# A change to a kernel

A Trainium2 kernel in Tile. Each change is traced through the code before it is run; then its result is given, and at the end why.

## The inputs

From the reference program:

~~~python
D_MODEL = 2048
BATCH = 1
SEQ = 256
DEPTH = 1
CHUNK = 64
CONV_WIDTH = 1024
CONV_K = 3
HG_HEADS = 8
HG_DK = 128
HG_DV = 128
HG_WIDTH = HG_HEADS * HG_DK
HG_CHUNK = 16
ATT_HEADS = 8
ATT_DH = 128
ATT_WIDTH = ATT_HEADS * ATT_DH
ATT_LEFT_CHUNKS = 8
BAND = ATT_LEFT_CHUNKS + 1
MAX_REL_DIST = 256
D_FF = 4 * D_MODEL
PLE_DIM = 256
N_BRANCH = 3
EPS = 1e-6
LB_FLOOR = 1e-30
MASK_VALUE = -1e30
IN_COLS = 3 * CONV_WIDTH + 4 * HG_WIDTH + 3 * ATT_WIDTH + N_BRANCH * D_MODEL
kernel_name = "hybrid_gated_conv_hgrn2_chunkattn_encoder"
_drawn_inputs = setup_inputs
def setup_inputs(seed: int = 0) -> dict:
    key = jax.random.key(seed)
    ks = jax.random.split(key, 20)
    f32 = jnp.float32
    def nrm(k, shape, scale):
        return jax.random.normal(k, shape, f32) * scale
    return {
        "x": nrm(ks[0], (BATCH, SEQ, D_MODEL), 1.0),
        "p": nrm(ks[1], (DEPTH, BATCH, SEQ, PLE_DIM), 1.0),
        "w_in": nrm(ks[2], (DEPTH, D_MODEL, IN_COLS), D_MODEL ** -0.5),
        "conv_w": nrm(ks[3], (DEPTH, CONV_K, CONV_WIDTH), CONV_K ** -0.5),
        "hg_lb_logits": nrm(ks[4], (DEPTH, HG_WIDTH), 0.5),
        "hg_norm_g": 1.0 + nrm(ks[5], (DEPTH, HG_DV), 0.02),
        "att_rel_bias": nrm(ks[6], (DEPTH, ATT_HEADS, 2 * MAX_REL_DIST + 1), 0.2),
        "w_branch": nrm(ks[7], (DEPTH, N_BRANCH, CONV_WIDTH, D_MODEL), CONV_WIDTH ** -0.5),
        "w_o": nrm(ks[8], (DEPTH, D_MODEL, D_MODEL), D_MODEL ** -0.5),
        "w_ff1": nrm(ks[9], (DEPTH, D_MODEL, D_FF), D_MODEL ** -0.5),
        "w_ff2": nrm(ks[10], (DEPTH, D_FF, D_MODEL), D_FF ** -0.5),
        "w_ple_in": nrm(ks[11], (DEPTH, PLE_DIM, D_MODEL), PLE_DIM ** -0.5),
        "w_ple_gate": nrm(ks[12], (DEPTH, D_MODEL, D_MODEL), D_MODEL ** -0.5),
        "g_mix": 1.0 + nrm(ks[13], (DEPTH, D_MODEL), 0.02),
        "g_ff": 1.0 + nrm(ks[14], (DEPTH, D_MODEL), 0.02),
        "g_ple": 1.0 + nrm(ks[15], (DEPTH, D_MODEL), 0.02),
        "g_final": 1.0 + nrm(ks[16], (D_MODEL,), 0.02),
    }
def setup_inputs(seed=0):
    import zlib
    import numpy as np
    out = dict(_drawn_inputs(seed))
    spreads = {}
    factors = {'hg_norm_g': 8.0, 'att_rel_bias': 4.234, 'g_ff': 3.489, 'g_ple': 8.0, 'g_final': 2.904}
    for name, (base, spread) in spreads.items():
        noise = np.random.default_rng([zlib.crc32(name.encode()), seed]).standard_normal(out[name].shape)
        drawn = base * np.exp(spread * noise) if base else spread * noise
        out[name] = __import__('jax').numpy.asarray(drawn.astype(out[name].dtype))
    for name, factor in factors.items():
        out[name] = (out[name] * factor).astype(out[name].dtype)
    return out
~~~

## The kernel

This version passes the check below.

~~~python
from contextlib import ExitStack
import concourse.bass as bass
import concourse.tile as tile
from concourse import mybir
from concourse._compat import with_exitstack
F32 = mybir.dt.float32
F32R = mybir.dt.float32r
U32 = mybir.dt.uint32
AF = mybir.ActivationFunctionType
ALU = mybir.AluOpType
AX = mybir.AxisListType
P = 128
T = 256
D = 2048
NK = D // P
CW = 1024
DFF = 8192
PLE = 256
EPS = 1e-6
LB_FLOOR = 1e-30
MASK = -1e30
MAX_REL = 256
GH = 4
NFG = 4
FT = DFF // P // NFG
WARM = 8
NORM_AT = 5
NC = D // 512
TURN_AT = 2
HALF = D // 2
GATES = ((1, "hg"), (2, "at"), (0, "cv"))
SEVEN = (1, 2, 4, 6)
SEVEN_FF = (2, 3, 5)
C_CB, C_CC, C_CH, C_HQ, C_HF, C_HI, C_HG, C_AQ, C_AK, C_AV = [1024 * i for i in range(10)]
C_GA, C_GB, C_GC = 10240, 12288, 14336
def units():
    def tile_a(name, row, col, n):
        return [("a", name, row + 1024 * j, col) for j in range(n)]
    def tile_b(name, col, row=0, n=8):
        return [("b", name, row + 256 * j, col) for j in range(n)]
    def half_b(name, col, row=0, n=8, seven=()):
        for g in range(n):
            r = row + 256 * g
            if g in seven:
                yield "c", name, (r, col), (r, col + 512)
                yield "c", name, (r + P, col + 512), (r + P, col)
            else:
                yield "b", name, r, col
                yield "b", name, r, col + 512
    out = []
    for g in range(2):
        out += tile_b("w_in", C_HI + 512 * g)
        out += tile_b("w_in", C_HG + 512 * g)
        for h in range(4 * g, 4 * g + 4):
            for c in (C_HQ, C_HF):
                out += tile_a("w_in", 0, c + P * h, 2)
        for h in range(4 * g, 4 * g + 4):
            for c in (C_AQ, C_AK):
                out += tile_a("w_in", 0, c + P * h, 2)
        out += tile_b("w_in", C_AV + 512 * g)
    for h in range(2):
        out += half_b("w_branch", HALF * h, GATES[0][0] * CW, 4)
    for j, _ in GATES:
        for h in range(2):
            out += half_b("w_in", (C_GA, C_GB, C_GC)[j] + HALF * h, seven=SEVEN)
            if j == GATES[0][0]:
                for i in range(4 * h, 4 * h + 4):
                    for c in (C_CC, C_CH, C_CB):
                        out += tile_a("w_in", 0, c + P * i, 2)
            else:
                out += half_b("w_branch", HALF * h, j * CW, 4)
    for c in range(NC):
        out += tile_b("w_o", 512 * c)
    for c in range(NC):
        out += tile_b("w_ple_in", 512 * c, 0, 1)
    for f in range(NFG):
        for h in range(2):
            out += half_b("w_ff1", f * 2048 + HALF * h, seven=SEVEN_FF)
        for h in range(2):
            out += half_b("w_ff2", HALF * h, f * 2048, seven=SEVEN_FF)
    for c in range(NC):
        out += tile_b("w_ple_gate", 512 * c)
    return out
@with_exitstack
def encoder_kernel(ctx: ExitStack, tc: tile.TileContext, xT, xtok, pT, wst, gains, gfin, convw, lblog,
                   normg, relb, out):
    nc = tc.nc
    V, S, G, PE = nc.vector, nc.scalar, nc.gpsimd, nc.tensor
    cst = ctx.enter_context(tc.tile_pool(name="cst", bufs=1))
    wp = ctx.enter_context(tc.tile_pool(name="wp", bufs=5))
    big = ctx.enter_context(tc.tile_pool(name="big", bufs=1))
    ev = ctx.enter_context(tc.tile_pool(name="ev", bufs=6))
    PS = bass.MemoryType.PSUM
    acc = tc.alloc_tile_pool(name="acc", bufs=4, space=PS, reuse_waits="tile")
    bgp = tc.alloc_tile_pool(name="bgp", bufs=2, space=PS, reuse_waits="tile")
    class Banks:
        def __init__(self, pool, name):
            self.pool, self.name = pool, name
        def tile(self, shape, dtype, name):
            return self.pool.tile(shape, dtype, name=self.name, tag="bank")
    def tt(out_, a, b, op):
        V.tensor_tensor(out_, a, b, op=op)
    gn = cst.tile([P, 3, NK], F32, name="gn")
    zeros = cst.tile([P, P], F32, name="zeros")
    V.memset(zeros, 0.0)
    wz = bgp.tile([P, 512], F32, name="bg")
    for _ in range(WARM):
        PE.matmul(wz[:, 0:P], zeros, zeros, start=True, stop=True)
    warm = cst.tile([P, 2], F32, name="warm")
    V.memset(warm, 1.0)
    S.activation(warm[:, 0:1], warm[:, 1:2], AF.Copy)
    g_mix, g_ff, g_ple = (gn[:, j, :] for j in range(3))
    xr = big.tile([P, NK, T], F32, name="xr", tag="b16", bufs=2)
    class Stream:
        def __init__(self):
            self.n = 0
            self.raw = None
        def whole(self):
            assert self.n % 2 == 0 and self.n >= 8
            raw = wp.tile([P, 2, 1024], F32, name="raw", bufs=3)
            nc.sync.dma_start(raw, wst[self.n // 2].rearrange("p (a b) -> p a b", a=2))
            self.n += 2
            return raw.rearrange("p a b -> p (a b)")
        def unit(self, hi=None, lo=None, adds=False):
            r, half = divmod(self.n, 2)
            if half == 0:
                self.raw = wp.tile([P, 2, 1024], F32, name="raw", bufs=3)
                if r == 0:
                    for k in range(4):
                        a, b = divmod(k, 2)
                        w = slice(512 * b, 512 * b + 512)
                        nc.sync.dma_start(self.raw[:, a, w], wst[0, :, 512 * k:512 * k + 512])
                        if k == 0:
                            nc.sync.dma_start(gn, gains)
                        load_x(k, 1)
                elif r < 4:
                    for j in range(2):
                        load_x(4 * r + 2 * j, 2)
                        nc.sync.dma_start(self.raw[:, j, :], wst[r, :, 1024 * j:1024 * j + 1024])
                else:
                    nc.sync.dma_start(self.raw, wst[r].rearrange("p (a b) -> p a b", a=2))
            self.n += 1
            raw = self.raw[:, half, :]
            if hi is None:
                hi = wp.tile([P, 1024], F32R, name="hi")
            if lo is None:
                lo = wp.tile([P, 1024], F32R, name="lo")
            if adds:
                assert r >= 4
                S.activation(lo, raw, AF.Copy, scale=-1.0)
                G.dma_start(lo, raw, accum_op=ALU.add)
                S.activation(hi, raw, AF.Copy)
                return hi, lo
            m = 2 if r < 4 else 1
            for j in range(m):
                w = slice(1024 // m * j, 1024 // m * (j + 1))
                if r < 4:
                    k = 4 * r + 2 * half + j
                    split(XN[:, k, :], xr[:, k, :], g_mix[:, k:k + 1])
                S.activation(hi[:, w], raw[:, w], AF.Copy)
                tt(lo[:, w], raw[:, w], hi[:, w].bitcast(F32), ALU.subtract)
            return hi, lo
    XN = big.tile([P, NK, 512], F32R, name="XN", tag="b32")
    def load_x(k, n):
        nc.sync.dma_start(xr[:, k:k + n, :], xT[:, k:k + n, :])
    def split(dst, src, gain=None):
        if gain is None:
            S.activation(dst[:, 0:T], src, AF.Copy)
            tt(dst[:, T:2 * T], src, dst[:, 0:T].bitcast(F32), ALU.subtract)
        else:
            S.activation(dst[:, 0:T], src, AF.Copy, scale=gain)
            V.scalar_tensor_tensor(dst[:, T:2 * T], src, gain, dst[:, 0:T].bitcast(F32),
                                   op0=ALU.mult, op1=ALU.subtract)
    def wide(name="wide"):
        return ev.tile([P, 512], F32, name=name, tag="w2")
    def narrow(name):
        return wide(name)[:, 0:T]
    stream = Stream()
    nxt = stream.unit
    def mm_a(ps, unit, x, k0, nk=8, first=False, last=False, w0=0):
        hi, lo = unit
        for j in range(nk):
            w = slice(w0 + P * j, w0 + P * j + P)
            k = k0 + j
            PE.matmul(ps, hi[:, w], x[:, k, :], start=first and j == 0, stop=False,
                      skip_group_check=True)
            PE.matmul(ps[:, 0:T], lo[:, w], x[:, k, 0:T], start=False, stop=last and j == nk - 1,
                      skip_group_check=True)
    def joined(ps):
        t = narrow("t")
        S.activation(t, ps[:, T:2 * T], AF.Copy)
        s = narrow("s")
        tt(s, ps[:, 0:T], t, ALU.add)
        return s
    def prod_a(x, n=2):
        ps = acc.tile([P, 512], F32, name="ps")
        for j in range(n):
            mm_a(ps, nxt(), x, 8 * j, first=j == 0, last=j == n - 1)
            if j < n - 1:
                step()
        return joined(ps)
    side = []
    def step():
        for it in side[:]:
            if next(it, StopIteration) is StopIteration:
                side.remove(it)
    def mm_b(ps, unit, x, k0, t, first=False, last=False, part=slice(0, 512)):
        hi, lo = unit
        ps = ps[:, part]
        for j in range(2):
            w = slice(512 * j + part.start, 512 * j + part.stop)
            xh, xl = block(x, k0 + j, t)
            PE.matmul(ps, xh, hi[:, w], start=first and j == 0, stop=False)
            PE.matmul(ps, xh, lo[:, w], start=False, stop=False)
            PE.matmul(ps, xl, hi[:, w], start=False, stop=last and j == 1)
    def prod_t(x, n=8):
        ps = [acc.tile([P, 512], F32, name="ps") for _ in range(2)]
        for u in range(n):
            unit = nxt()
            for t in range(2):
                mm_b(ps[t], unit, x, 2 * u, t, first=u == 0, last=u == n - 1)
            step()
        return ps
    def mm3(ps, x, w, first=False, last=False):
        PE.matmul(ps, x[0], w[0], start=first, stop=False)
        PE.matmul(ps, x[0], w[1], start=False, stop=False)
        PE.matmul(ps, x[1], w[0], start=False, stop=last)
    def block(x, k, t):
        if isinstance(x, list):
            x, k = x[k // 8], k % 8
        return x[:, k, P * t:P * t + P], x[:, k, T + P * t:T + P * t + P]
    def split_w(w, n):
        hi = wp.tile([P, 1024], F32R, name="hi")
        lo = wp.tile([P, 1024], F32R, name="lo")
        S.activation(hi[:, 0:n], w, AF.Copy)
        tt(lo[:, 0:n], w, hi[:, 0:n].bitcast(F32), ALU.subtract)
        return [(hi[:, a:a + 512], lo[:, a:a + 512]) for a in range(0, n, 512)]
    def seven(c, y, x, k, xs, first, last):
        raw = stream.whole()
        b11, = split_w(raw[:, 0:512], 512)
        mm3(y[0], block(x, k, 0), b11, first, last)
        t13 = twp.tile([P, 1024], F32, name="tw", bufs=2)
        tt(t13, raw[:, 512:1536], raw[:, 0:1024], ALU.subtract)
        b22, b21 = split_w(raw[:, 1024:2048], 1024)
        mm3(c[1], (xs[:, 3, :], xs[:, 7, :]), b22)
        mm3(c[0], block(x, k + 1, 0), b21)
        t24 = twp.tile([P, 1024], F32, name="tw", bufs=2)
        tt(t24[:, 0:512], raw[:, 1024:1536], t13[:, 0:512], ALU.subtract)
        tt(t24[:, 512:1024], raw[:, 1536:2048], t24[:, 0:512], ALU.subtract)
        t1, t3 = split_w(t13, 1024)
        mm3(y[1], (xs[:, 0, :], xs[:, 4, :]), t1, first, last)
        mm3(y[3], (xs[:, 2, :], xs[:, 6, :]), t3, first, last)
        t2, t4 = split_w(t24, 1024)
        mm3(y[2], (xs[:, 1, :], xs[:, 5, :]), t2, first, last)
        mm3(c[2], block(x, k + 1, 1), t4)
    def forms(xs, a):
        f = ev.tile([P, 4, P], F32, name="f", tag="w2")
        tt(f[:, 0, :], a[:, 0, P:T], a[:, 1, P:T], ALU.add)
        tt(f[:, 1, :], f[:, 0, :], a[:, 0, 0:P], ALU.subtract)
        tt(f[:, 2, :], a[:, 0, 0:P], a[:, 0, P:T], ALU.subtract)
        tt(f[:, 3, :], a[:, 1, 0:P], f[:, 1, :], ALU.subtract)
        S.activation(xs[:, 0:4, :], f, AF.Copy)
        tt(xs[:, 4:8, :], f, xs[:, 0:4, :].bitcast(F32), ALU.subtract)
    def prod_h(x, n=8, xs={}, adds=False, into=None):
        c = [acc.tile([P, 512], F32, name="ps") for _ in range(4)]
        y = o = None
        for g in range(n):
            if g in xs:
                if y is None:
                    y = [acc.tile([P, 512], F32, name="ps") for _ in range(4)]
                seven(c, y, x, 2 * g, xs[g], g == min(xs), g == max(xs))
                step()
                continue
            for h in range(2):
                unit = nxt(adds=adds and h == 0)
                for t in range(2):
                    mm_b(c[2 * t + h], unit, x, 2 * g, t, first=g == 0, last=g == n - 1)
                step()
            if xs and g > max(xs) and o is None:
                o = [wide("o") for _ in range(4)]
                S.activation(o[0], y[0], AF.Copy)
                tt(o[1], y[2], o[0], ALU.add)
                tt(o[2], y[3], o[1], ALU.add)
                tt(o[1], y[1], o[1], ALU.add)
                tt(o[3], y[1], o[2], ALU.add)
                if into:
                    for i in range(4):
                        tt(into[i], into[i], o[i], ALU.add)
                    o = into
        if not xs:
            return c
        for i in range(4):
            tt(o[i], c[i], o[i], ALU.add)
        return o
    def prod_b(x, dst, swish=False):
        ps = prod_t(x)
        def evacuate():
            yield
            yield
            for t in range(2):
                r = rcol[:, t:t + 1]
                if swish:
                    S.activation(dst[:, t, :], ps[t], AF.Sigmoid, scale=r)
                    V.scalar_tensor_tensor(dst[:, t, :], ps[t], r, dst[:, t, :], op0=ALU.mult,
                                           op1=ALU.mult)
                else:
                    S.activation(dst[:, t, :], ps[t], AF.Copy, scale=r)
        side.append(evacuate())
    def turn(src, c, put, at=TURN_AT):
        for _ in range(at):
            yield
        for q in range(2):
            pt = bgp.tile([P, 2, T], F32, name="bg")
            for b in range(2):
                for t in range(2):
                    PE.transpose(pt[:, b, P * t:P * t + P],
                                 src[t][:, P * (2 * q + b):P * (2 * q + b) + P], ident)
            put(4 * c + 2 * q, pt)
    ident = cst.tile([P, P], F32, name="ident")
    ones_d = cst.tile([P, P], F32, name="ones_d")
    mask1 = cst.tile([P, 64], F32, name="mask1")
    masks = {H: cst.tile([P, 3, 32 // H], F32, name=f"mask{H}") for H in (2, 8, 32)}
    epst = cst.tile([P, 1], F32, name="epst")
    G.memset(ones_d, 1.0 / D)
    G.memset(epst, EPS)
    G.memset(ident, 1.0)
    G.affine_select(out=ident, in_=ident, compare_op=ALU.is_equal, fill=0.0, base=0,
                    pattern=[[-1, P]], channel_multiplier=1)
    def block_mask(m, step, lo, n):
        count = m.shape[1]
        G.memset(m, 1.0)
        G.affine_select(out=m, in_=m, compare_op=ALU.is_ge, fill=0.0, base=-lo,
                        pattern=[[-step, count]], channel_multiplier=1)
        G.affine_select(out=m, in_=m, compare_op=ALU.is_ge, fill=0.0, base=lo + n - 1,
                        pattern=[[step, count]], channel_multiplier=-1)
    block_mask(mask1, 2, 0, 1)
    for H, m in masks.items():
        for j in range(3):
            block_mask(m[:, j, :], 4 * H, j * H, H)
    rstd = cst.tile([P, T], F32, name="rstd")
    rcol = cst.tile([P, 2], F32, name="rcol")
    def norm1():
        for _ in range(NORM_AT):
            yield
        a = p1.tile([P, 4, T], F32, name="sq4", tag="aq")
        S.activation(a, xr[:, 0:4, :], AF.Square)
        for r in range(1, 4):
            yield
            b = p1.tile([P, 4, T], F32, name="sq4", tag=("ak", "av")[r % 2])
            S.activation(b, xr[:, 4 * r:4 * r + 4, :], AF.Square)
            tt(a, a, b, ALU.add)
        tt(a[:, 0:2], a[:, 0:2], a[:, 2:4], ALU.add)
        tt(a[:, 0], a[:, 0], a[:, 1], ALU.add)
        S.activation(rstd, mean_square(a[:, 0]), AF.Sqrt, bias=epst)
        V.reciprocal(rstd, rstd)
        yield
        pc = bgp.tile([P, 512], F32, name="bg")
        for t in range(2):
            PE.matmul(pc[:, t:t + 1], rstd[:, P * t:P * t + P], ones_d[:, 0:1], start=True, stop=True)
        S.activation(rcol, pc[:, 0:2], AF.Copy, scale=float(D // P))
    def mean_square(ss):
        pr = bgp.tile([P, 512], F32, name="bg")
        PE.matmul(pr[:, 0:T], ones_d, ss, start=True, stop=True)
        return pr[:, 0:T]
    yhg = big.tile([P, 8, 512], F32R, name="yhg", tag="b16", bufs=2)
    yat = big.tile([P, 8, 512], F32R, name="yat", tag="b16", bufs=2)
    p1 = tc.alloc_tile_pool(name="p1", bufs=1, reuse_waits="tile")
    def scaled(dst):
        tt(dst, prod_a(XN), rstd, ALU.mult)
        step()
    cw = cst.tile([P, 3, 8], F32, name="cw")
    lbl = cst.tile([P, 8], F32, name="lbl")
    ng = cst.tile([P, 1], F32, name="ng")
    lb = cst.tile([P, 8], F32, name="lb")
    le = cst.tile([P, 8], F32, name="le")
    lr = cst.tile([P, 8], F32, name="lr")
    lbf = cst.tile([P, 8], F32, name="lbf")
    oml = cst.tile([P, 8], F32, name="oml")
    def small_inputs():
        nc.sync.dma_start(cw, convw)
        nc.sync.dma_start(lbl, lblog)
        nc.sync.dma_start(ng, normg)
        tt(lb, lbl, lbl, ALU.subtract)
        S.activation(le, lb, AF.Exp)
        V.reciprocal(lr, le)
        tt(le, le, lr, ALU.mult)
        tt(lb, le, le, ALU.subtract)
        V.tensor_scalar(lbf, lb, LB_FLOOR, None, op0=ALU.max)
        V.tensor_scalar(oml, lb, -1.0, 1.0, op0=ALU.mult, op1=ALU.add)
    def hgrn(g, W, q, f, k, sg, v):
        n8 = 2 * GH
        AT = p1.tile([P, n8, P], F32, name="AT")
        X = p1.tile([P, GH, P], F32, name="X")
        G.memset(AT, 0.0)
        qa, ka, fa = (a.rearrange("p h t -> p (h t)") for a in (q, k, f))
        Wt = W.rearrange("p (h t) c -> p h t c", t=2)
        def scores(t):
            pl = bgp.tile([P, GH, T], F32, name="pl", bufs=1)
            for h in range(GH):
                PE.matmul(pl[:, h, 0:192], k[:, h, P * t:P * t + P], W[:, 2 * h + t, :],
                          start=True, stop=True)
            return pl, AT[:, GH * t:GH * t + GH, :]
        q2, k2, f2 = (a.rearrange("p (n two) -> p n two", two=2) for a in (qa, ka, fa))
        tt(q.rearrange("p h (t c) -> p h t c", t=2), Wt[:, :, :, 0:P],
           f.rearrange("p h (t c) -> p h t c", t=2), ALU.mult)
        S.activation(W[:, :, P:192], q2[:, :, 1].rearrange("p (c n) -> p c n", n=64), AF.Copy)
        yield
        yield
        id_b = ident.bitcast(U32)[:, None, :].to_broadcast([P, GH, P])
        m_b = mask1.bitcast(U32)[:, None, :].to_broadcast([P, GH, 64])
        for t in range(2):
            pl, at = scores(t)
            V.copy_predicated(at, id_b, pl[:, :, 0:P])
            V.copy_predicated(at.rearrange("p h (n two) -> p h n two", two=2)[:, :, :, 1], m_b,
                              pl[:, :, P:192])
            if t == 0:
                yield
        tt(q2[:, :, 1], q2[:, :, 1], f2[:, :, 0], ALU.mult)
        tt(k2[:, :, 0], k2[:, :, 0], f2[:, :, 1], ALU.mult)
        tot = p1.tile([P, GH * T // 2], F32, name="tot2")
        tt(tot, f2[:, :, 0], f2[:, :, 1], ALU.mult)
        for H in (2, 8, 32):
            n, nb = GH * T // (4 * H), 32 // H
            q4, k4 = (a.rearrange("p (n j i) -> p n j i", j=4, i=H) for a in (qa, ka))
            W6 = W.rearrange("p c (b j i) -> p (c b) j i", j=6, i=H)
            t4 = tot.rearrange("p (n j) -> p n j", j=4)
            def over(a, m):
                return a.to_broadcast([P, a.shape[1], m, H])
            S.activation(W6[:, :, 0:2, :], q4[:, :, 1:3, :], AF.Copy)
            S.activation(W6[:, :, 3, :], q4[:, :, 3, :], AF.Copy)
            tt(W6[:, :, 2::3, :], q4[:, :, 2:4, :], over(t4[:, :, 1:3, None], 2), ALU.mult)
            tt(W6[:, :, 4, :], W6[:, :, 5, :], t4[:, :, 1:2].to_broadcast([P, n, H]), ALU.mult)
            if H < 32:
                u = p1.tile([P, n, 2], F32, name=f"u{H}")
                nt = p1.tile([P, n], F32, name=f"tot{4 * H}")
                tt(u[:, :, 1], t4[:, :, 2], t4[:, :, 3], ALU.mult)
                tt(u[:, :, 0], t4[:, :, 1], u[:, :, 1], ALU.mult)
                tt(nt, t4[:, :, 0], u[:, :, 0], ALU.mult)
            else:
                u = p1.tile([P, n, 2], F32, name=f"u{H}")
                tt(u[:, :, 1], t4[:, :, 2], t4[:, :, 3], ALU.mult)
                tt(u[:, :, 0], t4[:, :, 1], u[:, :, 1], ALU.mult)
            yield
            yield
            mk = masks[H].bitcast(U32)
            for t in range(2):
                pl, at = scores(t)
                a4 = at.rearrange("p h (b j i) -> p h b j i", j=4, i=H)
                p6 = pl[:, :, 0:192].rearrange("p h (b j i) -> p h b j i", j=6, i=H)
                for j, (tq, sk) in enumerate(((1, 0), (2, 1), (2, 0), (3, 2), (3, 0), (3, 1))):
                    m = mk[:, sk, None, :, None].to_broadcast([P, GH, nb, H])
                    V.copy_predicated(a4[:, :, :, tq, :], m, p6[:, :, :, j, :])
                if t == 0:
                    yield
            ks = slice(0, n, 2) if H == 32 else slice(0, n)
            qs = slice(1, n, 2) if H == 32 else slice(0, n)
            tt(q4[:, qs, 1:4, :], W6[:, qs, 0:5:2, :], over(t4[:, qs, 0:1, None], 3), ALU.mult)
            tt(k4[:, ks, 2, :], k4[:, ks, 2, :],
               t4[:, ks, 3:4].to_broadcast([P, k4[:, ks].shape[1], H]), ALU.mult)
            tt(k4[:, ks, 0:2, :], k4[:, ks, 0:2, :], over(u[:, ks, :, None], 2), ALU.mult)
            if H < 32:
                tot = nt
        yield
        pl = bgp.tile([P, GH, P], F32, name="bg")
        for h in range(GH):
            PE.matmul(pl[:, h, :], k[:, h, 0:P], q[:, h, P:T], start=True, stop=True)
        S.activation(X, pl, AF.Copy)
        yield
        yield
        os = p1.tile([P, 2, GH, P], F32, name="os", tag="W")
        ms = p1.tile([P, 2, GH], F32, name="ms")
        for t in range(2):
            po = bgp.tile([P, GH, P], F32, name="bg")
            for h in range(GH):
                v0, v1 = (v[:, u, P * h:P * h + P] for u in range(2))
                if t:
                    PE.matmul(po[:, h, :], X[:, h, :], v0, start=True, stop=False)
                    PE.matmul(po[:, h, :], AT[:, GH + h, :], v1, start=False, stop=True)
                else:
                    PE.matmul(po[:, h, :], AT[:, h, :], v0, start=True, stop=True)
            for h in range(GH):
                S.activation(os[:, t, h, :], po[:, h, :], AF.Square, accum_out=ms[:, t, h:h + 1])
            S.activation(ms[:, t, :], ms[:, t, :], AF.Sqrt, scale=1.0 / P, bias=epst)
            V.reciprocal(ms[:, t, :], ms[:, t, :])
            for h in range(GH):
                S.activation(os[:, t, h, :], po[:, h, :], AF.Copy, scale=ms[:, t, h:h + 1])
            tt(os[:, t], os[:, t], sg[:, t, :].rearrange("p (h c) -> p h c", h=GH), ALU.mult)
            yield
        for t in range(2):
            c = slice(P * t, P * t + P)
            pt = bgp.tile([P, GH, P], F32, name="bg")
            for h in range(GH):
                PE.transpose(pt[:, h, :], os[:, t, h, :], ident)
            hi = yhg[:, GH * g:GH * g + GH, c]
            S.activation(hi, pt, AF.Copy, scale=ng)
            V.scalar_tensor_tensor(yhg[:, GH * g:GH * g + GH, T + P * t:T + P * t + P], pt, ng,
                                   hi.bitcast(F32), op0=ALU.mult, op1=ALU.subtract)
            yield
    def attention(h, q, k, sT):
        yield
        scale = P ** -0.5
        bias = p1.tile([P, T], F32, name="bias", bufs=2)
        nc.sync.dma_start(bias, relb[h])
        G.memset(bias[0:64, 192:256], MASK)
        ps = bgp.tile([P, 512], F32, name="bg")
        PE.matmul(ps[:, 0:P], q[:, 0:P], k[:, 0:P], start=True, stop=True)
        PE.matmul(ps[:, P:384], q[:, P:T], k, start=True, stop=True)
        s = p1.tile([P, 384], F32, name="s_at", bufs=2)
        V.scalar_tensor_tensor(s[:, 0:P], ps[:, 0:P], scale, bias[:, P:T], op0=ALU.mult,
                               op1=ALU.add)
        V.scalar_tensor_tensor(s[:, P:384], ps[:, P:384], scale, bias, op0=ALU.mult,
                               op1=ALU.add)
        st = p1.tile([P, 8], F32, name="st", bufs=2)
        for i, (a, b) in enumerate(((0, P), (P, 384))):
            V.tensor_reduce(st[:, i:i + 1], s[:, a:b], axis=AX.X, op=ALU.max, negate=True)
            S.activation(s[:, a:b], s[:, a:b], AF.Exp, bias=st[:, i:i + 1],
                         accum_out=st[:, 2 + i:3 + i])
        V.reciprocal(st[:, 4:6], st[:, 2:4])
        for i, (a, b) in enumerate(((0, P), (P, 384))):
            S.activation(s[:, a:b], s[:, a:b], AF.Copy, scale=st[:, 4 + i:5 + i])
        yield
        yield
        yield
        pt = bgp.tile([P, 512], F32, name="bg")
        for i in range(3):
            PE.transpose(pt[:, P * i:P * i + P], s[:, P * i:P * i + P], ident)
        S.activation(sT, pt[:, 0:384], AF.Copy)
    side.append(norm1())
    for g in range(2):
        hv = p1.tile([P, 2, 512], F32, name="hv")
        hq = p1.tile([P, GH, T], F32, name="hq")
        hw = p1.tile([P, 2 * GH, 192], F32, name="W")
        hf = p1.tile([P, GH, T], F32, name="hf")
        hk = p1.tile([P, GH, T], F32, name="hk")
        hs = p1.tile([P, 2, 512], F32, name="hs")
        prod_b(XN, hv)
        prod_b(XN, hs, swish=True)
        if g == 0:
            small_inputs()
        for j in range(GH):
            h = GH * g + j
            tt(hw[:, 2 * j:2 * j + 2, 0:P], prod_a(XN).rearrange("p (t c) -> p t c", t=2),
               rstd.rearrange("p (t c) -> p t c", t=2), ALU.mult)
            step()
            z = narrow("z")
            scaled(z)
            S.activation(hf[:, j, :], z, AF.Sigmoid)
            V.tensor_scalar(hf[:, j, :], hf[:, j, :], oml[:, h:h + 1], lbf[:, h:h + 1],
                            op0=ALU.mult, op1=ALU.add)
            S.activation(hk[:, j, :], z, AF.Sigmoid, scale=-1.0)
            V.tensor_scalar(hk[:, j, :], hk[:, j, :], oml[:, h:h + 1], None, op0=ALU.mult)
        side.append(hgrn(g, hw, hq, hf, hk, hs, hv))
        av = p1.tile([P, 2, 512], F32, name="av")
        aq = p1.tile([P, GH, T], F32, name="aq")
        ak = p1.tile([P, GH, T], F32, name="ak")
        aw = p1.tile([P, GH, 384], F32, name="aw")
        for j in range(GH):
            scaled(aq[:, j, :])
            scaled(ak[:, j, :])
            side.append(attention(GH * g + j, aq[:, j, :], ak[:, j, :], aw[:, j, :]))
        prod_b(XN, av)
        while side:
            step()
        for j in range(GH):
            po = bgp.tile([P, 512], F32, name="bg")
            v0, v1 = (av[:, t, P * j:P * j + P] for t in range(2))
            PE.matmul(po[:, 0:T], v0, aw[:, j, 0:T], start=True, stop=False,
                      skip_group_check=True)
            PE.matmul(po[:, P:T], v1, aw[:, j, T:384], start=False, stop=True,
                      skip_group_check=True)
            split(yat[:, GH * g + j, :], po[:, 0:T])
    p1.release()
    bgp.release()
    acc.release()
    psum = tc.alloc_tile_pool(name="psum", bufs=8, space=PS, reuse_waits="tile")
    acc, bgp = Banks(psum, "ps"), Banks(psum, "bg")
    late = tc.alloc_tile_pool(name="late", bufs=1, reuse_waits="tile")
    p2 = tc.alloc_tile_pool(name="p2", bufs=1, reuse_waits="tile")
    twp = p2
    XS = {g: p2.tile([P, 8, P], F32R, name=f"XS{g}") for g in SEVEN}
    def rescale():
        for g in range(NK // 2):
            hi, lo = (XN[:, 2 * g:2 * g + 2, a:a + T] for a in (0, T))
            a = ev.tile([P, 2, T], F32, name="a", tag="w2")
            tt(a, hi.bitcast(F32), lo.bitcast(F32), ALU.add)
            tt(a, a, rstd[:, None, :].to_broadcast([P, 2, T]), ALU.mult)
            S.activation(hi, a, AF.Copy)
            tt(lo, a, hi.bitcast(F32), ALU.subtract)
            yield
            if g in SEVEN:
                forms(XS[g], a)
            yield
    m = p2.tile([P, 2, D], F32, name="m")
    side.append(rescale())
    for h in range(2):
        for q, b in enumerate(prod_h(yhg, 4, adds=True)):
            c = HALF * h + 512 * (q % 2)
            S.activation(m[:, q // 2, c:c + 512], b, AF.Copy)
    while side:
        step()
    ycv = late.tile([P, 8, 512], F32R, name="ycv", tag="c16")
    def conv(i):
        u = wide("u")
        y = narrow("z")
        G.memset(u[:, 0:2], 0.0)
        cc = prod_a(XN)
        step()
        tt(u[:, 2:T + 2], prod_a(XN), cc, ALU.mult)
        step()
        V.tensor_scalar(y, u[:, 2:T + 2], cw[:, 2, i:i + 1], None, op0=ALU.mult)
        V.scalar_tensor_tensor(y, u[:, 1:T + 1], cw[:, 1, i:i + 1], y, op0=ALU.mult, op1=ALU.add)
        V.scalar_tensor_tensor(y, u[:, 0:T], cw[:, 0, i:i + 1], y, op0=ALU.mult, op1=ALU.add)
        tt(y, prod_a(XN), y, ALU.mult)
        step()
        split(ycv[:, i, :], y)
    M = [None] * 2
    def put_m(k, pt):
        k, m = k % 8, M[k // 8]
        hi = m[:, k:k + 2, 0:T]
        S.activation(hi, pt, AF.Copy)
        tt(m[:, k:k + 2, T:2 * T], pt, hi.bitcast(F32), ALU.subtract)
    for i, (_, y) in enumerate(GATES):
        for h in range(2):
            sg = prod_h(XN, xs=XS)
            for s in sg:
                S.activation(s, s, AF.Sigmoid)
            ps = prod_h({"at": yat, "cv": ycv}[y], 4) if i else None
            for t in range(2):
                for n in range(2):
                    c = HALF * h + 512 * n
                    dst, s = m[:, t, c:c + 512], sg[2 * t + n]
                    if i == 0:
                        tt(dst, dst, s, ALU.mult)
                    else:
                        tt(s, ps[2 * t + n], s, ALU.mult)
                        tt(dst, dst, s, ALU.add)
            if i == 0:
                for c in range(4 * h, 4 * h + 4):
                    conv(c)
            if i == 2:
                M[h] = big.tile([P, 8, 512], F32R, name=f"M{h}", tag="b16", bufs=2)
                for c in (2 * h, 2 * h + 1):
                    side.append(turn([m[:, t, 512 * c:512 * c + 512] for t in range(2)], c, put_m))
    while side:
        step()
    p2.release()
    hh = late.tile([P, 2, D], F32, name="hh", tag="c16")
    for t in range(2):
        nc.sync.dma_start(hh[:, t, :], xtok[:, t, :])
    XF = big.tile([P, NK, 512], F32R, name="XF", tag="b32")
    def put_split(dst, gain=None, xs={}):
        def put(k, pt):
            d, i = (dst[k // 8], k % 8) if isinstance(dst, list) else (dst, k)
            if gain is not None and k // 2 not in xs:
                for b in range(2):
                    split(d[:, i + b, :], pt[:, b, :], gain[:, k + b:k + b + 1])
                return
            hi = d[:, i:i + 2, 0:T]
            if k // 2 in xs:
                a = ev.tile([P, 2, T], F32, name="a", tag="w2")
                for b in range(2):
                    g = 1.0 if gain is None else gain[:, k + b:k + b + 1]
                    S.activation(a[:, b, :], pt[:, b, :], AF.Copy, scale=g)
                pt = a
            S.activation(hi, pt, AF.Copy)
            tt(d[:, i:i + 2, T:2 * T], pt, hi.bitcast(F32), ALU.subtract)
            if k // 2 in xs:
                forms(xs[k // 2], pt)
        return put
    def chunk(c, t):
        return hh[:, t, 512 * c:512 * c + 512]
    def add_square(ss, c, t, w=slice(0, 512), at=None):
        at = c if at is None else at
        junk = wide()
        S.activation(junk[:, w], chunk(c, t)[:, w], AF.Square, accum_out=ss[:, t, at:at + 1])
    def mean_rows(dst, ss, t):
        V.tensor_reduce(dst[:, t:t + 1], ss[:, t, :], axis=AX.X, op=ALU.add)
        V.tensor_scalar(dst[:, t:t + 1], dst[:, t:t + 1], 1.0 / D, EPS, op0=ALU.mult, op1=ALU.add)
    def inverse_rms(dst, ss, t):
        mean_rows(dst, ss, t)
        S.activation(dst[:, t:t + 1], dst[:, t:t + 1], AF.Sqrt)
        V.reciprocal(dst[:, t:t + 1], dst[:, t:t + 1])
    p3 = tc.alloc_tile_pool(name="p3", bufs=1, reuse_waits="tile")
    PX = p3.tile([P, 2, 512], F32R, name="PX", tag="as0")
    pr = ev.tile([P, 2, T], F32, name="pr", tag="w2")
    nc.sync.dma_start(pr, pT)
    for k in range(2):
        split(PX[:, k, :], pr[:, k, :])
    ss = cst.tile([P, 2, NC], F32, name="ss")
    for c in range(NC):
        ps = prod_t(M)
        for t in range(2):
            tt(chunk(c, t), ps[t], chunk(c, t), ALU.add)
            add_square(ss, c, t)
    pe = big.tile([P, 2, D], F32, name="pe", tag="b16", bufs=2)
    XFS = {g: p3.tile([P, 8, P], F32R, name=f"XFS{g}") for g in SEVEN_FF}
    put_xf = put_split(XF, g_ff, XFS)
    r2 = cst.tile([P, 2], F32, name="r2")
    for t in range(2):
        inverse_rms(r2, ss, t)
    def turn_xf(c):
        hs = [wide("hs") for _ in range(2)]
        for t in range(2):
            S.activation(hs[t], chunk(c, t), AF.Copy, scale=r2[:, t:t + 1])
        return turn(hs, c, put_xf, 0)
    for c in range(NC):
        ps = prod_t(PX, 1)
        for t in range(2):
            V.tensor_copy(pe[:, t, 512 * c:512 * c + 512], ps[t])
        if c >= 2:
            for _ in turn_xf(c - 2):
                pass
    side.append(turn_xf(2))
    side.append(turn_xf(3))
    twp = p3
    A = [big.tile([P, FT // 2, 512], F32R, name="A0", tag="b16", bufs=2),
         p3.tile([P, FT // 2, 512], F32R, name="A1")]
    AS = {g: p3.tile([P, 8, P], F32R, name=f"AS{g}", tag=f"as{i}") for i, g in enumerate(SEVEN_FF)}
    for f in range(NFG):
        for h in range(2):
            o = prod_h(XF, xs=XFS)
            for s in o:
                S.activation(s, s, AF.Relu)
                S.activation(s, s, AF.Square)
            for n in range(2):
                side.append(turn([o[n], o[2 + n]], 2 * h + n, put_split(A, None, AS), 3))
        if f == NFG - 1:
            XG = big.tile([P, NK, 512], F32R, name="XG", tag="b32")
        for h in range(2):
            prod_h(A, xs=AS, into=[chunk(2 * h + n, t) for t in range(2) for n in range(2)])
            if f == NFG - 1:
                for c in (2 * h, 2 * h + 1):
                    side.append(turn([chunk(c, t) for t in range(2)], c, put_split(XG, g_ple),
                                     3))
                    for t in range(2):
                        add_square(ss, c, t)
    r3 = cst.tile([P, 2], F32, name="r3")
    ss2 = cst.tile([P, 2, NC + 1], F32, name="ss2")
    V.memset(ss2, 0.0)
    rf = cst.tile([P, 2], F32, name="rf")
    def gated(c, t, ps, w=slice(0, 512), at=None, last=False):
        sg = wide()[:, w]
        h = chunk(c, t)[:, w]
        S.activation(sg, ps[:, w], AF.Sigmoid, scale=r3[:, t:t + 1])
        if last:
            S.activation(rf[:, t:t + 1], sg[:, 0:1], AF.Sqrt)
        sp = wide()[:, w]
        tt(sp, sg, pe[:, t, 512 * c:512 * c + 512][:, w], ALU.mult)
        tt(h, h, sp, ALU.add)
        add_square(ss2, c, t, w, at)
    def write(t):
        c = NC - 1
        V.scalar_tensor_tensor(chunk(c, t), chunk(c, t), rf[:, t:t + 1], gf[:, 512 * c:D],
                               op0=ALU.mult, op1=ALU.mult)
        nc.sync.dma_start(out[:, t, 512 * c:D], chunk(c, t))
        for i in (1, 0, 2):
            if i % 2:
                V.tensor_scalar(chunk(i, t), chunk(i, t), rf[:, t:t + 1], None, op0=ALU.mult)
            else:
                S.activation(chunk(i, t), chunk(i, t), AF.Copy, scale=rf[:, t:t + 1])
            queue = S if t and i % 2 == 0 else nc.sync
            queue.dma_start(out[:, t, 512 * i:512 * i + 512], chunk(i, t))
    p3.release()
    pf = tc.alloc_tile_pool(name="pf", bufs=1, reuse_waits="tile")
    gf = pf.tile([P, D], F32, name="gf")
    nc.sync.dma_start(gf, gfin.to_broadcast([P, D]))
    for t in range(2):
        inverse_rms(r3, ss, t)
    for c in range(NC - 1):
        ps = prod_t(XG)
        for t in range(2):
            gated(c, t, ps[t])
            tt(chunk(c, t), chunk(c, t), gf[:, 512 * c:512 * c + 512], ALU.mult)
    p4 = tc.alloc_tile_pool(name="p4", bufs=1, reuse_waits="tile")
    his = p4.tile([P, 6, 1024], F32R, name="his")
    los = big.tile([P, 4, 1024], F32R, name="los", tag="b16", bufs=2)
    los2 = p4.tile([P, 2, 1024], F32R, name="los2")
    ps = [acc.tile([P, 512], F32, name="ps") for _ in range(3)]
    us = []
    for u in range(8):
        us.append(nxt(his[:, u, :], los[:, u, :] if u < 4 else los2[:, u - 4, :]) if u < 6 else nxt())
        mm_b(ps[0], us[u], XG, 2 * u, 0, first=u == 0, last=u == 7)
    gated(NC - 1, 0, ps[0])
    halves = [slice(0, 256), slice(256, 512)]
    for i, w in enumerate(halves):
        for u in range(8):
            mm_b(ps[1 + i], us[u], XG, 2 * u, 1, first=u == 0, last=u == 7, part=w)
        if i == 0:
            inverse_rms(rf, ss2, 0)
            write(0)
        gated(NC - 1, 1, ps[1 + i], w, NC - 1 + i, last=i == 1)
    inverse_rms(rf, ss2, 1)
    write(1)
    p4.release()
    pf.release()
    late.release()
    psum.release()
def kernel(**inputs):
    import numpy as np
    import concourse.bacc as bacc
    from concourse.bass_utils import run_bass_kernel_spmd
    a = {k: np.asarray(v) for k, v in inputs.items()}
    w = {k: a[k].reshape(-1, a[k].shape[-1]) for k in
         ("w_in", "w_branch", "w_o", "w_ff1", "w_ff2", "w_ple_in", "w_ple_gate")}
    us = units()
    assert len(us) % 2 == 0
    wst = np.empty((len(us) // 2, P, 2, 1024), np.float32)
    for n, (kind, name, *at) in enumerate(us):
        m, dst = w[name], wst[n // 2, :, n % 2, :]
        if kind == "a":
            r, c = at
            dst.reshape(P, 8, P)[:] = m[r:r + 1024, c:c + P].reshape(8, P, P).transpose(1, 0, 2)
        elif kind == "c":
            for i, (r, c) in enumerate(at):
                dst[:, 512 * i:512 * i + 512] = m[r:r + P, c:c + 512]
        else:
            r, c = at
            dst.reshape(P, 2, 512)[:] = m[r:r + 256, c:c + 512].reshape(2, P, 512).transpose(1, 0, 2)
    def feature_major(m, n):
        return np.ascontiguousarray(m.reshape(T, n, P).transpose(2, 1, 0))
    def token_major(m):
        return np.ascontiguousarray(m.reshape(2, P, -1).transpose(1, 0, 2))
    def per_partition(v, n):
        return v.reshape(n, P).T
    arrays = {
        "xT": feature_major(a["x"][0], NK),
        "xtok": token_major(a["x"][0]),
        "pT": feature_major(a["p"][0, 0], 2),
        "wst": wst.reshape(-1, P, 2048),
        "gains": np.ascontiguousarray(np.stack(
            [per_partition(a[k].reshape(-1), NK) for k in ("g_mix", "g_ff", "g_ple")], 1)),
        "gfin": a["g_final"].reshape(1, D),
        "convw": np.ascontiguousarray(np.stack([per_partition(a["conv_w"][0, j], 8) for j in range(3)], 1)),
        "lblog": np.ascontiguousarray(per_partition(a["hg_lb_logits"][0], 8)),
        "normg": np.ascontiguousarray(a["hg_norm_g"][0].reshape(P, 1)),
        "relb": np.ascontiguousarray(a["att_rel_bias"][0][
            :, MAX_REL + P + np.arange(P)[:, None] - np.arange(T)[None, :]]),
    }
    nc = bacc.Bacc("TRN2", target_bir_lowering=False, num_devices=1)
    args = [nc.dram_tensor(k, v.shape, F32, kind="ExternalInput").ap() for k, v in arrays.items()]
    out = nc.dram_tensor("out", (P, 2, D), F32, kind="ExternalOutput").ap()
    with tile.TileContext(nc) as tc:
        encoder_kernel(tc, *args, out)
    r = run_bass_kernel_spmd(nc, [arrays], core_ids=[0])
    o = r.results[0]["out"]
    return np.ascontiguousarray(o.transpose(1, 0, 2)).reshape(1, T, D)
~~~

## The check

Each version is built for the chip and then run in the instruction-level simulator with its race detector on. The run must end, and the outputs must be finite and agree with the reference within bounds. A version can fail by a data race, a semaphore race, a deadlock, NaN or inf, wrong values, a read of memory that it has not written, or a refusal by the build. The simulator fills memory that was never written with NaN and refuses most reads of bytes that still belong to an earlier tile. Tile gives a tile its slot at its first write; tiles of one tag take their slots in the order in which the code first writes them, while other ready work may be reordered; a deadlock over slots is found when the kernel is built. The race detector takes semaphore waits and drains, with what follows from them, as order. Queue order serves between TensorE's matmuls and transposes, except in the row-tile case below; on another engine it does not order a compute instruction's write after an earlier compute instruction's read, whatever the distance. It also counts as data races, when nothing orders them, two engines on one PSUM bank and 32-partition quadrant, reads included; two matmuls from different row tiles of one tiling mode into one bank and quadrant; and two Pool instructions in which different Q7 cores both read or both write the same 16 partitions, the cores being counted from each operand's start partition. A wait on an engine's compute instruction covers its earlier compute instructions. Most reads of SBUF or PSUM bytes last written under another tensor's name are refused, padding included.

## Change 1, to the kernel above

~~~diff
--- before.py
+++ after.py
@@ -31,6 +31,7 @@
 GATES = ((1, "hg"), (2, "at"), (0, "cv"))
 SEVEN = (1, 2, 4, 6)
 SEVEN_FF = (2, 3, 5)
+SEVEN_O = (2, 4, 6)
 C_CB, C_CC, C_CH, C_HQ, C_HF, C_HI, C_HG, C_AQ, C_AK, C_AV = [1024 * i for i in range(10)]
 C_GA, C_GB, C_GC = 10240, 12288, 14336
 def units():
@@ -69,8 +70,8 @@
                         out += tile_a("w_in", 0, c + P * i, 2)
             else:
                 out += half_b("w_branch", HALF * h, j * CW, 4)
-    for c in range(NC):
-        out += tile_b("w_o", 512 * c)
+    for h in range(2):
+        out += half_b("w_o", HALF * h, seven=SEVEN_O)
     for c in range(NC):
         out += tile_b("w_ple_in", 512 * c, 0, 1)
     for f in range(NFG):
@@ -227,7 +228,8 @@
         PE.matmul(ps, x[1], w[0], start=False, stop=last)
     def block(x, k, t):
         if isinstance(x, list):
-            x, k = x[k // 8], k % 8
+            n = x[0].shape[1]
+            x, k = x[k // n], k % n
         return x[:, k, P * t:P * t + P], x[:, k, T + P * t:T + P * t + P]
     def split_w(w, n):
         hi = wp.tile([P, 1024], F32R, name="hi")
@@ -577,7 +579,7 @@
     late = tc.alloc_tile_pool(name="late", bufs=1, reuse_waits="tile")
     p2 = tc.alloc_tile_pool(name="p2", bufs=1, reuse_waits="tile")
     twp = p2
-    XS = {g: p2.tile([P, 8, P], F32R, name=f"XS{g}") for g in SEVEN}
+    XS = {g: p2.tile([P, 8, P], F32R, name=f"XS{g}", tag=f"xs{i}") for i, g in enumerate(SEVEN)}
     def rescale():
         for g in range(NK // 2):
             hi, lo = (XN[:, 2 * g:2 * g + 2, a:a + T] for a in (0, T))
@@ -613,12 +615,29 @@
         tt(y, prod_a(XN), y, ALU.mult)
         step()
         split(ycv[:, i, :], y)
+    def put_split(dst, gain=None, xs={}):
+        def put(k, pt):
+            d, i = (dst[k // 8], k % 8) if isinstance(dst, list) else (dst, k)
+            if gain is not None and k // 2 not in xs:
+                for b in range(2):
+                    split(d[:, i + b, :], pt[:, b, :], gain[:, k + b:k + b + 1])
+                return
+            hi = d[:, i:i + 2, 0:T]
+            if k // 2 in xs:
+                a = ev.tile([P, 2, T], F32, name="a", tag="w2")
+                for b in range(2):
+                    g = 1.0 if gain is None else gain[:, k + b:k + b + 1]
+                    S.activation(a[:, b, :], pt[:, b, :], AF.Copy, scale=g)
+                pt = a
+            S.activation(hi, pt, AF.Copy)
+            tt(d[:, i:i + 2, T:2 * T], pt, hi.bitcast(F32), ALU.subtract)
+            if k // 2 in xs:
+                forms(xs[k // 2], pt)
+        return put
     M = [None] * 2
-    def put_m(k, pt):
-        k, m = k % 8, M[k // 8]
-        hi = m[:, k:k + 2, 0:T]
-        S.activation(hi, pt, AF.Copy)
-        tt(m[:, k:k + 2, T:2 * T], pt, hi.bitcast(F32), ALU.subtract)
+    MS = {g: p2.tile([P, 8, P], F32R, name=f"MS{g}", tag=f"xs{g // 2 - 2}" if g > 3 else "ms")
+          for g in SEVEN_O}
+    put_m = put_split(M, None, MS)
     for i, (_, y) in enumerate(GATES):
         for h in range(2):
             sg = prod_h(XN, xs=XS)
@@ -643,30 +662,10 @@
                     side.append(turn([m[:, t, 512 * c:512 * c + 512] for t in range(2)], c, put_m))
     while side:
         step()
-    p2.release()
     hh = late.tile([P, 2, D], F32, name="hh", tag="c16")
     for t in range(2):
         nc.sync.dma_start(hh[:, t, :], xtok[:, t, :])
     XF = big.tile([P, NK, 512], F32R, name="XF", tag="b32")
-    def put_split(dst, gain=None, xs={}):
-        def put(k, pt):
-            d, i = (dst[k // 8], k % 8) if isinstance(dst, list) else (dst, k)
-            if gain is not None and k // 2 not in xs:
-                for b in range(2):
-                    split(d[:, i + b, :], pt[:, b, :], gain[:, k + b:k + b + 1])
-                return
-            hi = d[:, i:i + 2, 0:T]
-            if k // 2 in xs:
-                a = ev.tile([P, 2, T], F32, name="a", tag="w2")
-                for b in range(2):
-                    g = 1.0 if gain is None else gain[:, k + b:k + b + 1]
-                    S.activation(a[:, b, :], pt[:, b, :], AF.Copy, scale=g)
-                pt = a
-            S.activation(hi, pt, AF.Copy)
-            tt(d[:, i:i + 2, T:2 * T], pt, hi.bitcast(F32), ALU.subtract)
-            if k // 2 in xs:
-                forms(xs[k // 2], pt)
-        return put
     def chunk(c, t):
         return hh[:, t, 512 * c:512 * c + 512]
     def add_square(ss, c, t, w=slice(0, 512), at=None):
@@ -680,24 +679,23 @@
         mean_rows(dst, ss, t)
         S.activation(dst[:, t:t + 1], dst[:, t:t + 1], AF.Sqrt)
         V.reciprocal(dst[:, t:t + 1], dst[:, t:t + 1])
-    p3 = tc.alloc_tile_pool(name="p3", bufs=1, reuse_waits="tile")
-    PX = p3.tile([P, 2, 512], F32R, name="PX", tag="as0")
+    PX = [ev.tile([P, 1, 512], F32R, name="PX", tag="w2") for _ in range(2)]
     pr = ev.tile([P, 2, T], F32, name="pr", tag="w2")
     nc.sync.dma_start(pr, pT)
     for k in range(2):
-        split(PX[:, k, :], pr[:, k, :])
+        split(PX[k][:, 0, :], pr[:, k, :])
     ss = cst.tile([P, 2, NC], F32, name="ss")
-    for c in range(NC):
-        ps = prod_t(M)
+    for h in range(2):
+        prod_h(M, xs=MS, into=[chunk(2 * h + n, t) for t in range(2) for n in range(2)])
         for t in range(2):
-            tt(chunk(c, t), ps[t], chunk(c, t), ALU.add)
-            add_square(ss, c, t)
+            for c in (2 * h, 2 * h + 1):
+                add_square(ss, c, t)
+    p2.release()
+    p3 = tc.alloc_tile_pool(name="p3", bufs=1, reuse_waits="tile")
     pe = big.tile([P, 2, D], F32, name="pe", tag="b16", bufs=2)
     XFS = {g: p3.tile([P, 8, P], F32R, name=f"XFS{g}") for g in SEVEN_FF}
     put_xf = put_split(XF, g_ff, XFS)
     r2 = cst.tile([P, 2], F32, name="r2")
-    for t in range(2):
-        inverse_rms(r2, ss, t)
     def turn_xf(c):
         hs = [wide("hs") for _ in range(2)]
         for t in range(2):
@@ -707,6 +705,9 @@
         ps = prod_t(PX, 1)
         for t in range(2):
             V.tensor_copy(pe[:, t, 512 * c:512 * c + 512], ps[t])
+        if c == 1:
+            for t in range(2):
+                inverse_rms(r2, ss, t)
         if c >= 2:
             for _ in turn_xf(c - 2):
                 pass
~~~

### Trace

1. The hunks, in order.
- `SEVEN_O = (2, 4, 6)`; `w_o` is streamed by `half_b` (still 32 units).
- `block` divides by `x[0].shape[1]` instead of 8.
- `XS` tiles get tags `xs0`..`xs3` in `p2` (`bufs=1`).
- `put_split` moves up; `MS` tiles in `p2` get tags `ms`, `xs0`, `xs1`; `put_m` now calls `forms`.
- `p2.release()` moves behind the `w_o` product, and `p3` is allocated after it.
- `PX` becomes two `[P, 1, 512]` tiles of tag `w2` in `ev` (`bufs=6`).
- `w_o` goes through `prod_h(M, xs=MS, into=...)`: eight PSUM banks, `o` tiles of tag `w2`, `tw` tiles of `p2`.
- `inverse_rms(r2, ss, t)` moves into the PLE loop at `c == 1`.

2. Stream. Each `half_b` group yields two units, so `self.n` stays even at every `stream.whole()`. Groups 2, 4, 6 are packed as "c" and `prod_h` takes `seven` for the same keys of `MS`. The order is consistent.

3. `block`. For `M` and `A`, `shape[1]` is 8 as before. For `PX`, n = 1 and `mm_b` with k0 = 0 reads `PX[0][:, 0, ...]` and `PX[1][:, 0, ...]`, both written by `split(PX[k][:, 0, :], pr[:, k, :])` over columns 0:512. The tile is 2 KiB per partition, equal to the other `w2` tiles.

4. `MS` tags. g = 2 gives `ms`; g = 4 gives `xs0`, the slot of `XS[1]`; g = 6 gives `xs1`, the slot of `XS[2]`. `turn` calls `put(4 * c + 2 * q, pt)`, so k // 2 = 2c + q. `MS[2]` is written at c = 1, q = 0, a turn appended at i = 2, h = 0, while `XS` is still read at h = 1. Its tag `ms` is separate, so nothing waits. `MS[4]` (c = 2) and `MS[6]` (c = 3) are written by turns appended after the last `prod_h(XN, xs=XS)`. `XS[1]` and `XS[2]` have no later readers, and the slots come free. With `gain` None, `g = 1.0` is an immediate scale, the path that `put_split(A, None, AS)` takes; `a` is written for both b before `forms` reads it.

5. SBUF while `p2` lives, in KiB per partition. `wp`: raw 3 × 8, hi 5 × 4, lo 5 × 4 = 64. `big`: b16 2 × 16 + b32 32 = 64. `ev`: 6 × 2 = 12. `late`: 16. `p2`: before 16 (XS) + 16 (m) + 8 (tw) = 40, now 44 with `ms`. `cst`: zeros, ident, ones_d 1.5, rstd 1, mask1 0.25, masks about 0.3, gn 0.2, small tiles below 1, so about 4. The total is about 204. The Trainium skill, page "SBUF — State Buffer", gives about 208 usable. In bytes: 200 KiB = 204,800; `cst` is 512 × 3 + 1024 + 256 + 192 + 64 + 32 + 192 + 96 + about 16 tiles × 32 = 3,904; the sum is 208,704 against about 212,800. It fits. The `p3` phase keeps 12 + 16 + 12 + 8 = 48 KiB, larger than 44, and that size is unchanged.

6. Does `hh` get its slot? It shares `c16` with `ycv`, whose last reader is `prod_h(ycv, 4)` at i = 2, h = 1, ahead of the `hh` DMAs in code.

7. PSUM in the `w_o` product. `while side: step()` drains all turns first, so no `bg` tile is open. Four `c` and four `y` tiles use eight banks of eight. At h = 0 `y` is freed by the `o` sums after g = 7, and `c` by the closing `tt(o[i], c[i], o[i], ALU.add)`. g = 0 and g = 7 are plain groups, so `c` gets its `start` and its `stop`.

8. Tag `w2` during the `w_o` product: do six slots suffice? `PX[0]` and `PX[1]` are written before the product, since tiles of one tag are first written in code order: `pr` by its DMA, then `PX[0]`, `PX[1]`, then the `o` tiles. `pr` is freed after the two `split` calls. Both `PX` tiles stay live until `prod_t(PX, 1)` at c = 3 of the PLE loop. That leaves four slots.
- h = 0, after g = 7: `o = [wide("o") for _ in range(4)]` takes all four; six of six are held.
- `tt(into[i], into[i], o[i], ALU.add)` is the last read of each `o[i]`, because `o = into` follows. The four slots come free.
- `add_square` then takes four `junk` tiles, each write-only and free after its activation.
- h = 1 repeats this. The count is tight but closes.

9. Tag `w2` in the PLE loop, with both `PX` tiles held and four slots left. c = 0 and c = 1 allocate nothing in `ev`. At c = 2, `turn_xf(0)` runs:
- `hs[0]`, `hs[1]` take two slots; four of six are held.
- q = 0: k = 0, k // 2 = 0 is not in `XFS` (2, 3, 5), so `split` runs with no `ev` tile.
- q = 1: k = 2, k // 2 = 1, the same. `hs` is freed after these transposes.

At c = 3, `prod_t(PX, 1)` is the last reader of `PX`, and it stands in code before `turn_xf(1)`:
- `hs` takes two slots; q = 0 has k = 4, group 2, so `a` and `f` take two more while `hs` is still needed by q = 1.
- Even with `PX` counted, this is 2 + 2 + 2 = 6. It fits, and q = 1 (group 3) finds `PX`, `a` and `f` released.

10. Could the slots be handed out in rotation, so that a tile waits on a `PX` slot whose release lies behind it? In rotation the first `junk` tile would meet the slot of `PX[0]`, six allocations after it, and `PX` is freed only by matmuls behind the `w_o` product. The passing code decides this: in the gates loop four `sg` tiles stay live while `conv` is not yet run, which proves little, but `turn_xf(2)` and `turn_xf(3)` hold four `hs` tiles at once, and in the FF loop four `o` tiles stay live through `turn`, which allocates `a` and `f` for groups 2 and 3 (four tiles), then the sixth slot's successor. After four `o`, `a`, `f`, the seventh tile in rotation would need `o[0]`, read by turn n = 0 only, which has finished by then. Rotation is therefore not excluded by that case. Tile's scheduler allocates from a free pool at first write, and on that rule steps 8 and 9 stand.

11. `w2` in the gates loop at i = 2. Turns for c = 0, 1 step during `prod_h(XN, xs=XS)` at h = 1, at the third `step()`. They need `bg` banks while `c` holds four and `y`, opened at g = 1, holds four. Steps fall at g = 0 (two) and g = 1 (one), so the third step comes after `y` is written and eight banks are held until g = 7. That timing is unchanged: `TURN_AT = 2` yields at steps one and two and works at step three. This contradicts a passing kernel unless recounted: the passing code has the same `turn` line, so the transposes wait for a bank freed after g = 7, other ready work being reordered past them, or the later bank tiles are simply first written afterwards. No bank tile is first written between g = 1 and g = 7, so deferral is possible.

12. What the change adds to that deferral. At step three, c = 1, q = 0 now allocates `a` and `f` of tag `w2`. `a` is written from `pt`, which needs a bank. A bank is freed only when `y[0]` is read by `S.activation(o[0], y[0], AF.Copy)` after g = 7. `o[0]` is a `w2` tile written later in code than `a` and `f`. Same-tag order forces `a` before `o[0]`. The cycle: `a` waits on `pt`, `pt` on a bank, the bank on `o[0]`, `o[0]` on `a`. The `c` banks need `o` as well. The old `put_m` touched no `w2` tile, which is why the passing code escaped. In the FF loop `at = 3` and `SEVEN_FF` starting at 2 put the turns at step four, before `y` opens.

13. `r2` is written at c == 1 and first read in `turn_xf(0)` at c = 2; `ss` is complete by then.

14. Weighing. Indices, space and `r2` close. The cycle of step 12 between the eight banks and tag `w2` holds on every schedule, so the build should report a deadlock over slots.

Verdict before the run: it deadlocks (chance of passing: 14 in 100).

### Result

The version deadlocked.

~~~text
DeadlockException: Deadlock detected!
Tile hh_7563 (needed by I-7564, InstDMACopy from kernel.py::667) is waiting for a slot of tag 'c16' of pool 'late' (bufs=1); all of that tag's slots are held by ycv_3641.
Tile bg_7077 (needed by I-7078, InstMatmult from kernel.py::318) is waiting for a slot of tag 'bank' of pool 'psum' (bufs=8); all of that tag's slots are held by ps_6991, ps_6992, ps_6993, ps_6994, ps_7029, ps_7030, ps_7031, ps_7032.
Tile hi_7456 (needed by I-7458, InstActivation from kernel.py::161) is waiting for a slot of tag 'hi' (without tag= or offset=, a tile's tag is its name) of pool 'wp' (bufs=5); all of that tag's slots are held by hi_7372, hi_7388, hi_7406, hi_7422, hi_7440.
Tile raw_7614 (needed by I-7615, InstDMACopy from kernel.py::142) is waiting for a slot of tag 'raw' (without tag= or offset=, a tile's tag is its name) of pool 'wp' (bufs=3); all of that tag's slots are held by raw_7438, raw_7472, raw_7580.
If the tiles on a line above must be live at the same time, raise bufs= for their tag or give some of them another tag.
  line 843, in kernel: with tile.TileContext(nc) as tc:
~~~

## Trying a fix

Step 12 found it: bg_7077 is the `pt` bank at step three of i = 2, h = 1; ps_6991 to ps_6994 are `c`, ps_7029 to ps_7032 `y`. The hh, hi and raw waits are likely downstream. The turns can work before `y` opens: `TURN_AT` sets this.

~~~diff
--- before.py
+++ after.py
@@ -27,5 +27,5 @@
 NORM_AT = 5
 NC = D // 512
-TURN_AT = 2
+TURN_AT = 1
 HALF = D // 2
 GATES = ((1, "hg"), (2, "at"), (0, "cv"))
~~~

With `TURN_AT = 1` both turns work at the second step of g = 0. `c` holds four banks, and four serve `pt`; `a` and `f` precede `o` without needing `y`. Only these turns use the default; those with 3 work before their `y` opens at g = 2. The h = 1 turns drain with no product open. Remaining risks are the six `w2` slots with `PX` held, the space total of step 5 and a hidden race; passing is likelier. Chance of passing: 83 in 100.

The patched version passed the check.

The pass confirms that working one step earlier, before `y` opens, removes the deadlock with all of `SEVEN_O` kept, and that the six `w2` slots and the space suffice; the patched version was not run on a chip. It cures the fault. With `c` in four banks and the `pt` tiles ahead of `y` on the same tag, the `y` tiles can now have to wait for the `pt` banks to be read out; that wait closes no cycle, since reading them out needs neither `y` nor `o`. It gives up one step of delay before these transposes. A larger `TURN_AT`, past the `o` sums, would likely serve too; it was not tried.

## Why change 1 failed

The check's rule decides the case: tiles of one tag are first written in code order, so an `o` tile may not overtake the `a` of a turn that stands before it in the code. The message does not name `w2`; that link comes from the code. Before the change the turns could be deferred past g = 7, because the old `put_m` wrote no `w2` tile and `o[0]` was free to empty a bank.

The build yields no program.

On a chip. The build stops while the instructions are being ordered, so no program exists and nothing reaches a chip.

The trace in hindsight. The verdict before the run was right. Step 12 decided it, on the step count of step 11. No bank that the turn could take was free, as the bank line of the message bears out. Step 4's "so nothing waits" holds only for the slot `ms`; the write of `MS[2]` hangs on the cycle. Step 6 cleared `hh`, which the message lists only as a likely consequence. Step 10 rested on the free-pool rule after an inconclusive comparison. The patched version keeps both `PX` tiles in `w2` through the `w_o` product, so its pass bears out that rule and the room found in steps 8 and 9.

To carry over. When a change makes a deferred side generator write a tile of a shared tag, find the `step()` at which it runs and what it waits on there. If it waits on full PSUM banks whose release needs a later tile of that same tag, the build deadlocks.
